# A change to a kernel

A Trainium2 kernel in raw Bass. Each change is traced through the code before it is run; then its result is given, and at the end why.

## The inputs

From the reference program:

~~~python
D_MODEL = 1024
BATCH = 1
SEQ = 512
DEPTH = 1
HEAD_DIM = 64
MIX_WIDTH = D_MODEL
NSA_WIDTH = MIX_WIDTH // 2
DSA_WIDTH = MIX_WIDTH - NSA_WIDTH
NSA_HEADS = NSA_WIDTH // HEAD_DIM
NSA_KV_HEADS = 2
NSA_KV_W = NSA_KV_HEADS * HEAD_DIM
DSA_HEADS = DSA_WIDTH // HEAD_DIM
DSA_KV_HEADS = 2
DSA_KV_W = DSA_KV_HEADS * HEAD_DIM
IDX_HEADS = 4
IDX_DIM = 64
CMP_BLOCK = 32
CMP_STRIDE = 16
CMP_HIDDEN = 256
SEL_BLOCK = 64
SEL_TOPN = 16
WINDOW = 512
DSA_TOPK_MAX = 256
ROPE_THETA = 10000.0
EPS = 1e-6
Q_BLOCK = 128
SEL_Q_BLOCK = 64
NEG = -1e30
FORCE = 1e6
ATTN_SCALE = HEAD_DIM ** -0.5
IN_WIDTHS = (NSA_WIDTH, NSA_KV_W, NSA_KV_W, NSA_KV_W, NSA_KV_W, NSA_KV_W, NSA_KV_W,
             3 * NSA_HEADS, NSA_WIDTH,
             DSA_WIDTH, DSA_KV_W, DSA_KV_W, IDX_HEADS * IDX_DIM, IDX_DIM, IDX_HEADS, DSA_WIDTH)
IN_COLS = sum(IN_WIDTHS)
DEPTH_2 = 2
CTX_LEN = 256
GRID_W = 64
N_MOD = 9
GROUP_W = 256
MIX_W = 4 * GROUP_W
FNET_HEADS = 4
FNET_HD = GROUP_W // FNET_HEADS
def setup_inputs(seed=0):
    out = dict(first_inputs(seed))
    for name, value in second_inputs(seed + 1).items():
        if name != "x":
            out[name + "_2"] = value
    return out
def setup_inputs(seed=0):
    import zlib
    import numpy as np
    out = dict(_drawn_inputs(seed))
    spreads = {}
    factors = {'norm_gain': 8.0,
     'nsa_q_gain': 8.0,
     'nsa_kc_gain': 30.849,
     'nsa_ks_gain': 8.0,
     'nsa_kw_gain': 8.0,
     'cmp_pe_k': 8.0,
     'cmp_k_b1': 29.246,
     'cmp_pe_v': 11.666,
     'cmp_v_b1': 64.0,
     'dsa_q_gain': 8.0,
     'dsa_k_gain': 8.0,
     'ctx_2': 200.0,
     'c_ctx_2': 66.968,
     'g_q_2': 200.0,
     'w_uq_2': 23.048,
     'g_kv_2': 200.0,
     'g_sgu_2': 200.0,
     'b_sgu_2': 200.0,
     's_pool_2': 175.488,
     'g_ffn2_2': 115.296,
     'b_ada_2': 5.333,
     'g_ffn1_2': 8.0,
     'w13_ffn1_2': 5.049,
     'w2_ffn1_2': 5.227,
     'g_mix_2': 19.602,
     'w_fnet_2': 64.0,
     'w_sgu_2': 3.789,
     'w_pool_2': 3.756,
     'w_ukv_2': 8.0}
    for name, (base, spread) in spreads.items():
        noise = np.random.default_rng([zlib.crc32(name.encode()), seed]).standard_normal(out[name].shape)
        drawn = base * np.exp(spread * noise) if base else spread * noise
        out[name] = jnp.asarray(drawn.astype(out[name].dtype))
    for name, factor in factors.items():
        out[name] = (out[name] * factor).astype(out[name].dtype)
    return out
~~~

## The kernel

This version passes the check below. Parts that the changes do not touch are left out, as marked.

~~~python
from contextlib import ExitStack, contextmanager
from itertools import count
import concourse.bass as bass
from concourse import mybir
P = 128
SERIAL = count()
F32 = mybir.dt.float32
F32R = mybir.dt.float32r
ALU = mybir.AluOpType
ACT = mybir.ActivationFunctionType
AX_X = mybir.AxisListType.X
D = 1024
KT = D // P
SEQ = 512
QT = SEQ // P
HD = 64
HEADS = 8
GROUPS = 2
PER_GROUP = HEADS // GROUPS
# ... lines 20 to 22 left out
CMP_PAD = 32
# ... lines 24 to 36 left out
ROW_COLS = _at - 3 * P
ROFF = {n: a - 3 * P for n, a in ROFF.items()}
COL_TILES = [("kc", 0), ("vc", 0), ("qi", 0), ("qi", 2), ("ki", 0), ("ks", 0), ("kw", 0), ("k_d", 0)]
# ... lines 40 to 45 left out
KEY_AT = dict(ks=0, kw=2, k_d=4)
KI_AT, N_KEYS = 6, 7
# ... lines 48 to 51 left out
N_ROT = _at
SCALE = HD ** -0.5
EPS = 1e-6
NEG = -2.0 ** 100
# ... lines 56 to 58 left out
TOK = SEQ + CTX
TT = TOK // P
N_MOD = 9
LAYERS = 2
FF = 2816
FT = FF // P
GW = 256
MH = 4
# ... lines 67 to 79 left out
    def __init__(self, sem, n=0):
        self.sem, self.n = sem, n
class Chain:
# ... lines 83 to 94 left out
    def link(self, ins):
        self.wait(self.mark(ins))
# ... lines 97 to 100 left out
    def sb(self, name, shape, dt=F32):
        return self.ctx.enter_context(self.nc.sbuf_tensor(name, shape, dt))
# ... lines 103 to 114 left out
    def __init__(self, c, sb=None):
# ... lines 116 to 121 left out
        self.rounded = c.tally("w_rounded").sem
# ... lines 123 to 132 left out
        for dst, src in parts:
# ... lines 134 to 151 left out
    c.ident = c.sb("ident", [P, P])
# ... lines 153 to 157 left out
    c.PS = c.ctx.enter_context(nc.psum_tensor("PS", [P, 8, 512], F32))
# ... lines 159 to 173 left out
    def __init__(self, c, sb, n, tag, made=False):
# ... lines 175 to 182 left out
        first, self.made = not self.made, True
# ... lines 184 to 189 left out
    def __init__(self, c, sb, spans, gains, shifts, tag, sq=None):
# ... lines 191 to 263 left out
        self.rounded = c.tally("x_rounded")
# ... lines 265 to 309 left out
def project_rows(c, ring, x, w, col0, n_cols, tiles, out, after=None, beside=None, share=None):
# ... lines 311 to 314 left out
    done = 2 if ring.ahead else 0
# ... lines 316 to 321 left out
    def bank(s, j):
        if first_use:
            return c.PS[:, 4 * (s % 2) + j, 0:256]
        return c.PS[:, 4 * (s % 2) + j // 2, (j % 2) * 256:(j % 2) * 256 + 256]
    with nc.Block() as block:
# ... lines 327 to 390 left out
        def _(pe):
            def products_of(i, k, js):
# ... lines 393 to 395 left out
                for j in js:
                    tok = slice(ts[j] * P, (ts[j] + 1) * P)
# ... lines 398 to 430 left out
def load_first(c, ring, x, dram, after):
    nc = c.nc
    loaded = [c.tally(f"lf_loaded{t}").sem for t in range(QT)]
    gain_in, squared, rooted, scaled, turned, rounded, split = (
        c.tally("lf_" + n).sem for n in ("gain_in", "squared", "rooted", "scaled", "turned", "rounded", "split"))
    with scope(nc) as sb:
        room = c.hT.rearrange("p k n -> p (k n)")
        rows, gain, sq = room[:, 0:QT * D].rearrange("p (t n) -> p t n", t=QT), room[:, QT * D:QT * D + D], room[:, QT * D + D:QT * D + 2 * D]
# ... lines 439 to 497 left out
def project_first(c, sb, ring, x, T, Q, KK, KL, Vx, rows, dram):
# ... lines 499 to 510 left out
    turned, stacked, split_done, key_ones = (c.tally("fp_" + n).sem for n in ("turned", "stacked", "split_done", "key_ones"))
    room = c.hT.rearrange("p k n -> p (k n)")
    X, XS = (room[:, i * 4 * SEQ:(i + 1) * 4 * SEQ].rearrange("p (q n) -> p q n", q=4) for i in range(2))
# ... lines 514 to 530 left out
    with nc.Block() as block:
# ... lines 532 to 547 left out
        def _(act):
            def stack(i):
                for n in tiles(i, rotated):
# ... lines 551 to 553 left out
                    if name in HEAD_AT:
                        at = HEAD_AT[name] + h
# ... lines 556 to 599 left out
        def _(dve):
# ... lines 601 to 627 left out
            def split(i):
                for n in tiles(i, rotated):
# ... lines 630 to 632 left out
                    if name in HEAD_AT:
                        at = HEAD_AT[name] + h
# ... lines 635 to 638 left out
                    else:
                        for g in range(GROUPS):
                            half, at = slice(g * HD, (g + 1) * HD), KEY_AT[name] + g
# ... lines 642 to 657 left out
        def _(pe):
# ... lines 659 to 665 left out
            def rows_of(i, t):
# ... lines 667 to 669 left out
                tok = slice(t * P, (t + 1) * P)
# ... lines 671 to 696 left out
def compress(c, T, KKc, KLc, Vc, dram, share):
    nc = c.nc
    w_in, small_in = c.tally("cmp_w_in"), c.tally("cmp_small_in")
    shifted, added = c.tally("cmp_shifted"), c.tally("cmp_added")
# ... lines 701 to 704 left out
    with scope(nc) as sb:
# ... lines 706 to 712 left out
        S = room[:, 0:4 * SEQ].rearrange("p (i g n) -> p i g n", i=2, g=GROUPS)
# ... lines 714 to 719 left out
        with nc.Block() as block:
# ... lines 721 to 741 left out
            def _(pe):
                pe.wait_ge(added.sem, 5)
# ... lines 744 to 765 left out
            def _(act):
# ... lines 767 to 776 left out
                nc.scalar.activation(kraw[:].rearrange("p g d -> p (g d)"), c.PS[0:CMP_PAD, 4, 0:GROUPS * HD],
                                     ACT.Copy).then_inc(silu_done.sem, 1)
                act.wait_ge(summed.sem, 1)
                nc.scalar.activation(rt[:], ss[:], ACT.Sqrt, bias=c.eps[0:CMP_PAD], scale=1.0 / HD).then_inc(rooted.sem, 1)
                act.wait_ge(kturned.sem, 1)
                nc.scalar.activation(KKc[:].rearrange("p g c -> p (g c)"), c.PS[:, 6, 0:GROUPS * CMP_PAD], ACT.Copy).then_inc(kmoved.sem, 1)
            @block.vector
            def _(dve):
                ch = c.dve.on(dve)
                nc.vector.memset(G, 0.0).then_inc(added.sem, 1)
# ... lines 787 to 789 left out
                dve.wait_ge(added.sem, 1)
                dve.wait_ge(small_in.sem, 16 * 8)
                dve.wait_ge(shifted.sem, 16 * 8)
                for i in range(2):
                    for g in range(GROUPS):
# ... lines 795 to 800 left out
                        last.then_inc(added.sem, 1)
# ... lines 802 to 804 left out
                nc.vector.reduce_sum(ss[:], sq[:], AX_X).then_inc(summed.sem, 1)
# ... lines 806 to 810 left out
                for a in range(2):
                    lo, hi = a * 32, a * 32 + 32
                    last = nc.vector.tensor_tensor(B[:, :, lo:hi], kraw[:, :, 32 - lo:64 - lo],
                                                   sin[:, None, lo:hi].to_broadcast([CMP_PAD, GROUPS, 32]), ALU.mult)
                ch.link(last)
                for a in range(2):
                    last = nc.vector.tensor_tensor(R2[:, :, a, :], A[:], B[:], ALU.add)
                last.then_inc(normed.sem, 1)
                dve.wait_ge(out_done.sem, 2)
                nc.vector.tensor_scalar(Vc[0:CMP_PAD, :, 0:HD], c.PS[0:CMP_PAD, 5, 0:GROUPS * HD].rearrange("p (g d) -> p g d", g=GROUPS),
                                        valid[:], None, ALU.mult)
# ... lines 822 to 828 stand in the diff
    with scope(nc) as sb:
        R = sb("ix_r", [P, 2, SEQ])
        wi = sb("ix_w", [P, QT, IDX_HEADS])
# ... lines 832 to 838 stand in the diff
                    if n >= 4:
                        pe.wait_ge(relu.sem, n - 3)
                    keys = (t + 1) * P
                    tok = slice(t * P, (t + 1) * P)
                    half = slice(HD * (h % 2), HD * (h % 2) + HD)
                    q = HEAD_AT["qi"] + h
                    nc.tensor.matmul(c.PS[:, n % 4, 0:keys], Q[:, q, tok], KK[:, KI_AT, 0:keys], start=True, stop=False)
                    nc.tensor.matmul(c.PS[:, n % 4, 0:keys], Q[half, q, tok], KL[half, KI_AT, 0:keys], start=False, stop=True
                                     ).then_inc(scored.sem, 1)
            @block.scalar
            def _(act):
                for n, (t, h) in enumerate(items):
                    act.wait_ge(scored.sem, n + 1)
                    if n >= 2:
                        act.wait_ge(added.sem, n - 1)
                    keys = (t + 1) * P
                    nc.scalar.activation(R[:, n % 2, 0:keys], c.PS[:, n % 4, 0:keys], ACT.Relu, scale=HD ** -0.5).then_inc(relu.sem, 1)
            @block.vector
# ... lines 857 to 863 stand in the diff
                    prev = tri[:, SEQ - keys:SEQ] if h == 0 else dst
                    dve.wait_ge(relu.sem, n + 1)
                    if h > 0:
                        dve.wait_ge(added.sem, n)
                    nc.vector.scalar_tensor_tensor(dst, R[:, n % 2, 0:keys], wi[:, t, h:h + 1], prev, ALU.mult,
                                                   ALU.add).then_inc(added.sem, 1)
class FirstUnit:
    def __init__(self, t, branch):
        self.t, self.branch = t, branch
        self.tiles = 1 if branch == "cmp" else t + 1
        self.keys = CMP_PAD if branch == "cmp" else (t + 1) * P
# ... lines 875 to 899 stand in the diff
    top = sb("top", [P, 8])
    first, row_first = [0], [0]
    for u in units:
# ... lines 903 to 931 stand in the diff
        def _(pe):
# ... lines 933 to 953 stand in the diff
                u = units[i]
                tok = slice(u.t * P, (u.t + 1) * P)
                heads = slice(u.head0 + PER_GROUP * g, u.head0 + PER_GROUP * (g + 1))
                keys = slice(0, CMP_PAD) if u.branch == "cmp" else slice(kt * P, (kt + 1) * P)
                k_hi, k_lo = (KKc[:, g, keys], KLc[0:68, g, keys]) if u.branch == "cmp" else (KK[:, u.kv + g, keys], KL[0:68, u.kv + g, keys])
                out = c.PS[0:CMP_PAD if u.branch == "cmp" else P, 2 + n % 2, :]
                if n >= 2:
                    pe.wait_ge(expd, n - 1)
# ... lines 962 to 968 stand in the diff
                elif u.branch == "dsa" and u.t > 0:
                    if g == 0 and kt == 0:
                        pe.wait_ge(picked, u.t)
                    mask = chosen_mask[:, sc_at[u.t] + kt * P:sc_at[u.t] + (kt + 1) * P]
                elif kt == u.t:
                    mask = trir[:]
                nc.tensor.matmul(out, k_hi, Q[:, heads, tok], start=True, stop=False)
                if mask is not None:
                    nc.tensor.matmul(out, mask, identr[:, None, :].to_broadcast([P, PER_GROUP, P]), start=False, stop=False)
                nc.tensor.matmul(out, k_lo, QR[0:68, i % 3, PER_GROUP * g:PER_GROUP * (g + 1), :], start=False, stop=True).then_inc(scored, 1)
            def weigh(n):
                i, g, kt = items[n]
                u = units[i]
                pe.wait_ge(expd, n + 1)
                if kt == 0 and i >= 1:
                    pe.wait_ge(kept, GROUPS * (i - 1) + g + 1)
                if u.branch == "cmp":
                    e, v = E[0:CMP_PAD, n % 3, :], Vc[0:CMP_PAD, g, :]
                else:
                    e, v = E[:, n % 3, :], Vx[:, kt, u.kv + g, :]
                nc.tensor.matmul(c.PS[0:66, 4 + g, :], v, e, start=(kt == 0), stop=(kt == u.tiles - 1)).then_inc(weighed, 1)
            def back(i):
# ... lines 991 to 1004 stand in the diff
                score(n)
# ... lines 1006 to 1019 stand in the diff
        def _(act):
            def copy_q(i):
                u = units[i]
                tok = slice(u.t * P, (u.t + 1) * P)
                if i >= 3:
                    act.wait_ge(scored, first[i - 2])
                for half in range(2):
                    last = nc.scalar.activation(QR[0:HD, i % 3, half:HEADS:2, :], Q[half * HD:(half + 1) * HD, u.head0 + half:u.head0 + HEADS:2, tok].bitcast(F32),
                                                ACT.Copy)
                last.then_inc(copied, 1)
            def move(i):
# ... lines 1031 to 1038 stand in the diff
                k = CMP_PAD if u.branch == "cmp" else P
                act.wait_ge(scored, n + 1)
                if n >= 3:
                    act.wait_ge(weighed, n - 2)
                nc.scalar.activation(E[0:k, n % 3, :], c.PS[0:k, 2 + n % 2, :], ACT.Exp, scale=SCALE).then_inc(expd, 1)
            def keep(i, g):
                act.wait_ge(weighed, last_item(i, g) + 1)
# ... lines 1046 to 1052 stand in the diff
            nc.scalar.activation(gates[:], rows[:, :, ROFF["gate"]:ROFF["gate"] + 3 * HEADS], ACT.Sigmoid).then_inc(gated, 1)
            for t in range(QT):
                z = rows[:, t, ROFF["z_n"]:ROFF["z_n"] + D]
                nc.scalar.activation(z, z, ACT.Silu).then_inc(z_ready, 1)
            for i in range(2):
                copy_q(i)
                move(i)
            for n, (i, g, kt) in enumerate(items):
                exp(n)
                if n == first[i] and i >= 1:
                    keep(i - 1, 1)
                if n == last_item(i, 0) + 1:
                    keep(i, 0)
                if n == first[i] and i + 2 < n_units:
                    copy_q(i + 2)
                    move(i + 2)
            keep(n_units - 1, 1)
        @block.gpsimd
        def _(pool):
            steps = [0]
            def done(ins):
                ins.then_inc(added, 1)
# ... lines 1075 to 1081 stand in the diff
                    pool.wait_ge(added, steps[0])
                for g in range(GROUPS):
                    last = nc.gpsimd.tensor_tensor(QR[64:68, i % 3, PER_GROUP * g:PER_GROUP * (g + 1), :],
                                                   Rv[64:68, i % 2, g, None, :].to_broadcast([4, PER_GROUP, P]),
                                                   negeye[64:68, :, None].to_broadcast([4, PER_GROUP, P]), ALU.mult)
                last.then_inc(spread, 1)
                pool.wait_ge(spread, i + 1)
            def add(i):
                u = units[i]
                if u.branch == "cmp":
                    return
                pool.wait_ge(finished, i + 1)
                pool.wait_ge(z_ready, QT)
                at, z_at = (512, ROFF["z_d"]) if u.branch == "dsa" else (0, ROFF["z_n"])
                dst, z = O[:, u.t, at:at + 512], rows[:, u.t, z_at:z_at + 512]
# ... lines 1097 to 1099 left out
                else:
                    done(nc.gpsimd.tensor_tensor(dst, dst, new, ALU.add))
                    pool.wait_ge(added, steps[0])
                if u.branch == "win":
                    done(nc.gpsimd.tensor_tensor(dst, dst, z, ALU.mult))
            for i in range(2):
                spread_max(i)
            for i in range(n_units):
                if i + 2 < n_units:
                    spread_max(i + 2)
                if i >= 1:
                    add(i - 1)
            add(n_units - 1)
# ... lines 1113 to 1138 stand in the diff
                ch.link(nc.vector.max(top[:], s))
                ch.link(nc.vector.match_replace(s, top[:], s, TAKEN))
                if r == TOPK // 8 - 1:
                    nc.vector.tensor_scalar(chosen_mask[:, sc_at[t]:sc_at[t] + (t + 1) * P], s, TAKEN_LIMIT, NEG,
                                            ALU.is_ge, ALU.mult).then_inc(picked, 1)
            def finish(i):
                u = units[i]
                dve.wait_ge(backed, i + 1)
                ps = c.PS[:, 6:8, 0:4 * 66].rearrange("p g (h d) -> p g h d", h=PER_GROUP)
                f = co[:, i % 2, :].rearrange("p (g h) -> p g h", g=GROUPS)
                ch.link(nc.vector.reciprocal(f, ps[:, :, :, HD]))
                if u.gate is not None:
                    if i == 0:
                        dve.wait_ge(gated, 1)
                    gate = gates[:, u.t].rearrange("p (g h b) -> p g h b", g=GROUPS, b=3)[:, :, :, u.gate]
                    ch.link(nc.vector.tensor_tensor(f, f, gate, ALU.mult))
                if u.branch == "cmp":
                    dst = O[:, u.t, 0:512].rearrange("p (g h d) -> p g h d", g=GROUPS, h=PER_GROUP)
                else:
                    if i >= 2:
                        dve.wait_ge(added, adds[i - 2])
                    dst = tmp[:, i % 2].rearrange("p (g h) d -> p g h d", g=GROUPS)
                for g in range(GROUPS):
                    last = nc.vector.tensor_tensor(dst[:, g], ps[:, g, :, 0:HD], f[:, g, :, None].to_broadcast([P, PER_GROUP, HD]), ALU.mult)
                last.then_inc(finished, 1)
            adds = []
# ... lines 1165 to 1187 stand in the diff
    def __init__(self, q, k, v, mask, group, at, scale, needs=0):
        self.q, self.k, self.v, self.mask, self.group, self.at, self.scale = q, k, v, mask, group, at, scale
        self.needs = needs
        self.keys = P * len(v)
        self.pieces = [(a, min(4, len(v) - a)) for a in range(0, len(v), 4)]
def attend(c, sb, tag, units, s_banks, pt_banks, out_banks, finish, between=None, chosen=None, share=None):
    nc = c.nc
    names = ["scored", "masked", "expd", "turned", "weighed", "drained"]
    scored, masked, expd, turned, weighed, drained = (c.tally("at_" + x) for x in names)
    b = {t: t.n for t in (scored, masked, expd, turned, weighed, drained)}
    moved = [c.tally("at_moved_even"), c.tally("at_moved_odd")]
    bm = [t.n for t in moved]
    most = max(u.keys for u in units)
    S = sb("at_s_" + tag, [P, 2, most])
# ... lines 1202 to 1205 left out
    first = [0]
# ... lines 1207 to 1212 left out
    with nc.Block() as block:
# ... lines 1214 to 1219 left out
        def _(pe):
            def score(i):
# ... lines 1222 to 1227 left out
                last.then_inc(scored.sem, 1)
            def turn(p):
                i, a, n = pieces[p]
                pe.wait_ge(expd.sem, b[expd] + i + 1)
                if p >= NPT:
                    pe.wait_ge(moved[(p - NPT) % 2].sem, bm[(p - NPT) % 2] + (p - NPT) // 2 + 1)
# ... lines 1234 to 1236 left out
                last.then_inc(turned.sem, 1)
            def weigh(p):
                i, a, n = pieces[p]
                u = units[i]
                pe.wait_ge(moved[p % 2].sem, bm[p % 2] + p // 2 + 1)
# ... lines 1242 to 1244 left out
                bank = out_banks[u.group % n_out]
# ... lines 1246 to 1249 left out
                last.then_inc(weighed.sem, 1)
# ... lines 1251 to 1286 left out
        def _(dve):
            ch = c.dve.on(dve)
            def mask(i):
# ... lines 1290 to 1335 left out
def project_cols(c, ring, x, w, tiles, spans, drain, after=None, wide=None, refill=None):
# ... lines 1337 to 1340 left out
    done = 2 if ring.ahead else 0
# ... lines 1342 to 1346 left out
    def ps(s, j, n, width):
# ... lines 1348 to 1430 left out
def turn_rows(c, tiles, n_tok_tiles, out, ring=None, refill=None):
    nc = c.nc
    turned, rounded, split = c.tally("tr_turned"), c.tally("tr_rounded"), c.tally("tr_split")
    b = {t: t.n for t in (turned, rounded, split)}
    items = [(j, a, min(a + 4, n_tok_tiles)) for j in range(len(tiles)) for a in range(0, n_tok_tiles, 4)]
    with nc.Block() as block:
# ... lines 1437 to 1450 left out
        def _(act):
            for n, (j, a, e) in enumerate(items):
                dst = out(j, a * P, e * P)
# ... lines 1454 to 1459 left out
        def _(dve):
            for n, (j, a, e) in enumerate(items):
                dst = out(j, a * P, e * P)
# ... lines 1463 to 1476 left out
class Ada:
# ... lines 1478 to 1486 left out
        self.silu_done, self.done = c.tally("cond_silu").sem, c.tally("ada_done").sem
        self.loaded = [c.tally(f"ada_loaded{i}").sem for i in range(self.SLOTS)]
        self.at = 0
        self.stages = 0
    def load_small(self, sp):
        for dst, src in self.small:
            sp.dma_start(dst, src).then_inc(self.small_in, 16)
class AdaShare:
    def __init__(self, ada, s, bufs, product, shares, finish, earlier=None):
# ... lines 1496 to 1499 left out
        self.first = ada.at
# ... lines 1501 to 1511 left out
    def load(self, sp, i):
        ada = self.ada
        for n in self.of(i):
            if n >= ada.SLOTS:
                sp.wait_ge(ada.done, n - ada.SLOTS + 1)
            sp.dma_start(self.bufs[n % ada.SLOTS], ada.w[n]).then_inc(ada.loaded[n % ada.SLOTS], 16)
    def vector(self, dve, ch, i):
        ada, nc = self.ada, self.ada.nc
        for n in self.of(i):
# ... lines 1521 to 1524 left out
            if n > self.first:
                dve.wait_ge(ada.done, n)
# ... lines 1527 to 1531 left out
            dot.then_inc(ada.done, 1)
    def finish(self, dve, ch, some=None):
# ... lines 1534 to 1538 left out
        dve.wait_ge(ada.done, max(l * N_MOD * KT + (m + 1) * KT for l, m in which))
        mods = [(l, v, m) for l, m in which for v in range(2)]
        at = lambda l, v, m: ada.c.mod[:, l, v, m * KT:(m + 1) * KT]
# ... lines 1542 to 1551 left out
def first_block(c, dram):
    nc = c.nc
    O = c.hT.rearrange("p k n -> p (k n)")[:, 0:QT * D].rearrange("p (t n) -> p t n", t=QT)
    with scope(nc) as sb1:
        rows = sb1("first_rows", [P, QT, ROW_COLS])
        Vx = sb1("first_v", [P, QT, 6, 66])
        T = sb1("cmp_t", [P, 2, SEQ])
        Q, KK, KL = sb1("Q", [P, N_ROT, SEQ], F32R), sb1("KK", [P, N_KEYS, SEQ], F32R), sb1("KL", [P, N_KEYS, SEQ], F32R)
        with scope(nc) as sb:
            ring = Ring(c, sb)
            x = Operand(c, sb, SEQ, "b1", made=True)
            load_first(c, ring, x, dram, first_step(ring, dram["w_in"]))
            project_first(c, sb, ring, x, T, Q, KK, KL, Vx, rows, dram)
        with scope(nc) as sb2:
            KKc, KLc = sb2("KKc", [P, GROUPS, CMP_PAD], F32R), sb2("KLc", [P, GROUPS, CMP_PAD], F32R)
            Vc = sb2("Vc", [CMP_PAD, GROUPS, 66])
            s_c, room = sb2("ada_s", [P, 2, D]), sb2("ada_room", [P, 3, D])
            share = AdaShare(c.ada, s_c, [room[:, 0], room[:, 1]], room[:, 2], [2] * 8, [(0, 0), (0, 1)])
            compress(c, T, KKc, KLc, Vc, dram, share)
# ... lines 1571 to 1579 stand in the diff
        self.rows = sb("refill", [P, 2, TT, 2 * P])
        self.src = [dram["x"].rearrange("(t p) n -> p t n", p=P), dram["ctx"].rearrange("(t p) n -> p t n", p=P)]
        self.loaded = [c.tally(f"rf_loaded{i}").sem for i in range(2)]
        self.turned, self.moved = c.tally("rf_turned").sem, c.tally("rf_moved").sem
    def load(self, sp, i):
        if i >= 2:
            sp.wait_ge(self.turned, 3 * (i - 1))
        for src, a, e in ((self.src[0], 0, QT), (self.src[1], QT, TT)):
            sp.dma_start(self.rows[:, i % 2, a:e, :], src[:, :, i * 2 * P:(i + 1) * 2 * P]).then_inc(self.loaded[i % 2], 16)
    def items(self, i):
        out = [(0, [(0, t, t) for t in range(QT)]), (1, [(1, t, t) for t in range(QT)]),
               (2, [(j, QT + t, 2 * j + t) for j in range(2) for t in range(2)])]
        return [(3 * i + q, blocks) for q, blocks in out]
    def bank(self, n):
        return self.c.PS[:, 2 * (n % 4) + 1, :]
    def tensor(self, pe, i, s):
        pe.wait_ge(self.loaded[i % 2], 32 * (i // 2 + 1))
        for n, blocks in self.items(i):
            if n >= 4:
                pe.wait_ge(self.moved, n - 3)
# ... lines 1600 to 1602 left out
            last.then_inc(self.turned, 1)
    def scalar(self, act, i):
        for n, blocks in self.items(i):
            act.wait_ge(self.turned, n + 1)
            q = n % 3
            if q < 2:
                dst, src = self.c.hT[:, 2 * i + q, 0:SEQ], self.bank(n)
            else:
                dst, src = self.c.hT[:, 2 * i:2 * i + 2, SEQ:TOK], self.bank(n).rearrange("p (j n) -> p j n", j=2)
            self.c.nc.scalar.activation(dst, src, ACT.Copy).then_inc(self.moved, 1)
    def wait(self, dve, i):
        dve.wait_ge(self.moved, 3 * i + 3)
def first_out(c, ring, dram, after):
    nc = c.nc
    O = c.hT.rearrange("p k n -> p (k n)")[:, 0:QT * D].rearrange("p (t n) -> p t n", t=QT)
    with scope(nc) as sb:
# ... lines 1619 to 1623 left out
        def drain(dve, ch, d, n, ps):
            return nc.vector.tensor_tensor(c.hT[:, d, 0:SEQ], ps, c.hT[:, d, 0:SEQ], ALU.add)
        project_cols(c, ring, x, dram["w_out"], ALL_TILES, [(0, SEQ)], drain, after, refill=refill)
# ... lines 1627 to 1632 left out
class Deferred(Operand):
# ... lines 1634 to 1639 left out
        self.ready, self.rounded = c.tally("x_ready"), c.tally("x_rounded")
        self.squared, self.added = c.tally("n_squared"), c.tally("n_added")
# ... lines 1642 to 1647 left out
    def scalar(self, act, meanwhile):
# ... lines 1649 to 1651 left out
        for k in range(KT):
            for (a, e), g in zip(self.spans, self.gains):
                last = nc.scalar.activation(self.hi[:, k, a:e], self.c.hT[:, k, a:e], ACT.Identity, scale=g[:, k:k + 1])
            last.then_inc(self.rounded.sem, 1)
        meanwhile()
        for k in range(KT):
            if k >= 4:
                act.wait_ge(self.added.sem, b[self.added] + k - 4)
# ... lines 1660 to 1693 left out
def ffn(c, sb, ring, x, w13, w2, gates, spans, tag, after=None, shares=None, finish=(), soon=None):
# ... lines 1695 to 1729 left out
    share = None
    if shares:
        room = x.sq.rearrange("p a n -> p (a n)")
        share = AdaShare(c.ada, sb("ada_s", [P, 2, D]), [room[:, 0:D], room[:, D:2 * D]], room[:, 2 * D:3 * D], shares, finish)
# ... lines 1734 to 1894 left out
        for dst, src in self.pairs:
# ... lines 1896 to 1900 left out
REST_TILES = [(OFF_F, P), (OFF_F + P, P), (OFF_P, P), (OFF_P + P, P)]
ALL_TILES = [(d * P, P) for d in range(KT)]
def mix_layer(c, ring, l, dram, after):
    nc = c.nc
    last = l == LAYERS - 1
# ... lines 1906 to 1909 left out
    with scope(nc) as sbm:
        mixf = sbm("mixf", [P, KT, n_out])
        with scope(nc) as sbo:
# ... lines 1913 to 1917 left out
            rows = sbo("sgu_rows", [P, TT, 2 * GW])
# ... lines 1919 to 1922 left out
            with scope(nc) as sbx:
# ... lines 1924 to 1926 left out
                kv = kv_tiles(dram, l)
# ... lines 1928 to 1957 left out
class Latent:
    SIZE = 4 * MH * QKW + 2 * MH * 64 + 2 * SEQ
    def __init__(self, c, l, room, dram):
        n = 2 * MH * QKW
        at = [0, n, 2 * n, 2 * n + 2 * MH * 64, 2 * n + 2 * MH * 64 + SEQ]
# ... lines 1963 to 1982 left out
        for rows, y, spans, rank, gain, sq, inv, banks in self.jobs:
# ... lines 1984 to 1987 left out
        for rows, y, spans, rank, gain, sq, inv, banks in self.jobs:
# ... lines 1989 to 1995 left out
        for m, (rows, y, spans, rank, gain, sq, inv, banks) in enumerate(self.jobs):
# ... lines 1997 to 2003 left out
        for m, (rows, y, spans, rank, gain, sq, inv, banks) in enumerate(self.jobs):
# ... lines 2005 to 2014 left out
def attention_mixer(c, l, spans, cqT, ckvT, krT, mixf, dram, gt, latent):
    nc = c.nc
    n_out = spans[-1][1]
    with scope(nc) as sb:
# ... lines 2019 to 2034 left out
        with scope(nc) as tmp:
# ... lines 2036 to 2039 left out
            with nc.Block() as block:
# ... lines 2041 to 2044 left out
                def _(pe):
                    loads.wait(pe)
                    for i, (what, h, n, a, e) in enumerate(items):
                        if i >= 6:
                            pe.wait_ge(taken.sem, t0 + i - 5)
                        bank = c.PS[:, i % 6, :]
# ... lines 2051 to 2065 left out
                def _(dve):
# ... lines 2067 to 2073 left out
                    for i, (what, h, n, a, e) in enumerate(items):
                        bank = c.PS[:, i % 6, :]
# ... lines 2076 to 2094 left out
        units, groups = [], []
# ... lines 2096 to 2173 left out
        self.S = [sb("pool_s%d" % w, [P, 2 if w < 8 else 1, ZL]) for w in (2, 4, 8, 16)]
# ... lines 2175 to 2190 left out
        for i, S in enumerate(self.S):
# ... lines 2192 to 2228 left out
        self.c, self.n_tt, self.rows, self.mixf = c, n_tt, rows, mixf
# ... lines 2230 to 2296 left out
def finish_output(c, dram, out):
    nc = c.nc
    g_in, stored = c.tally("final_gain_in"), c.tally("stored")
    squared, paired, summed, rooted, scaled, turned = (c.tally("o_" + x) for x in ("squared", "paired", "summed", "rooted", "scaled", "turned"))
    moved = [c.tally("o_moved_even"), c.tally("o_moved_odd")]
    items = [(half, t) for half in range(2) for t in range(QT)]
    with scope(nc) as sb:
# ... lines 2304 to 2306 left out
        rows = sb("o_rows", [P, QT, D])
# ... lines 2308 to 2418 left out
    cmp_neg = np.where(seen, 0.0, NEG)
    cmp_neg[:, N_CMP:] = -2.0 ** 97
    neg_eye = np.zeros((P, PER_GROUP))
    neg_eye[HD:HD + 4] = -np.eye(4)
    cmp_valid = (np.arange(CMP_PAD) < N_CMP)[:, None]
    tri = np.zeros((P, SEQ), f)
# ... lines 2425 to 2444 left out
        for at, length in zip(Z_AT, (SEQ, CTX)):
# ... lines 2446 to 2471 left out
    first = [OFF[n] + h * HD + np.arange(P) % (HD if n == "ki" else P) for n, h in COL_TILES]
# ... lines 2473 to 2501 left out
    dram = {n[3:-5]: nc.dram_tensor(n, a.shape, F32, kind="ExternalInput").ap() for n, a in arrays.items()}
# ... lines 2503 to 2506 left out
~~~

## The check

Each version is built for the chip and then run in the instruction-level simulator with its race detector on. The run must end, and the outputs must be finite and agree with the reference within bounds. A version can fail by a data race, a semaphore race, a deadlock, NaN or inf, wrong values, a read of memory that it has not written, or a refusal by the build. The simulator fills memory that was never written with NaN and refuses most reads of bytes that still belong to an earlier tile. The race detector takes semaphore waits and drains, with what follows from them, as order. Queue order serves between TensorE's matmuls and transposes, except in the row-tile case below; on another engine it does not order a compute instruction's write after an earlier compute instruction's read, whatever the distance. It also counts as data races, when nothing orders them, two engines on one PSUM bank and 32-partition quadrant, reads included; two matmuls from different row tiles of one tiling mode into one bank and quadrant; and two Pool instructions in which different Q7 cores both read or both write the same 16 partitions, the cores being counted from each operand's start partition. A wait on an engine's compute instruction covers its earlier compute instructions. Most reads of SBUF or PSUM bytes last written under another tensor's name are refused, padding included.

## Change 1, to the kernel above

~~~diff
--- before.py
+++ after.py
@@ -822,7 +822,7 @@
                 dve.wait_ge(kmoved.sem, 1)
                 ch.link(nc.vector.tensor_tensor(KLc[0:HD].rearrange("p g c -> p (g c)"), c.PS[0:HD, 6, 0:GROUPS * CMP_PAD],
                                                 KKc[0:HD].rearrange("p g c -> p (g c)").bitcast(F32), ALU.subtract))
-def index_scores(c, rows, Q, KK, KL, scores, tri, sc_at, dram):
+def index_scores(c, rows, Q, KK, KL, scores, tri, tabs, sc_at, dram):
     nc = c.nc
     tri_in, scored, relu, added = (c.tally("ix_" + x) for x in ("tri_in", "scored", "relu", "added"))
     items = [(t, h) for t in range(1, QT) for h in range(IDX_HEADS)]
@@ -832,7 +832,8 @@
         with nc.Block() as block:
             @block.sync
             def _(sp):
-                sp.dma_start(tri[:], dram["tri"]).then_inc(tri_in.sem, 16)
+                for dst, name in ((tri, "tri"), (tabs[0], "neg_eye"), (tabs[1], "cmp_neg")):
+                    sp.dma_start(dst[:], dram[name]).then_inc(tri_in.sem, 16)
             @block.tensor
             def _(pe):
                 for n, (t, h) in enumerate(items):
@@ -857,7 +858,7 @@
             def _(dve):
                 ch = c.dve.on(dve)
                 ch.link(nc.vector.tensor_scalar(wi[:], rows[:, :, ROFF["wi"]:ROFF["wi"] + IDX_HEADS], IDX_HEADS ** -0.5, None, ALU.mult))
-                dve.wait_ge(tri_in.sem, 16)
+                dve.wait_ge(tri_in.sem, 48)
                 for n, (t, h) in enumerate(items):
                     keys = (t + 1) * P
                     dst = scores[:, sc_at[t]:sc_at[t] + keys]
@@ -875,25 +876,25 @@
         self.head0 = HEAD_AT["q_d"] if branch == "dsa" else HEAD_AT["q_n"]
         self.kv = dict(cmp=None, sel=0, win=2, dsa=4)[branch]
         self.gate = dict(cmp=0, sel=1, win=2, dsa=None)[branch]
-        self.row_items = 1 if branch == "cmp" else HEADS
-def attend_first(c, sb, rows, O, Q, KK, KL, KKc, KLc, Vx, Vc, scores, sc_at, tri, dram, share):
+        self.per_row = HEADS if branch == "cmp" else min(PER_GROUP, 512 // self.keys)
+        self.row_items = HEADS // self.per_row
+def attend_first(c, sb, rows, O, Q, KK, KL, KKc, KLc, Vx, Vc, scores, sc_at, tri, tabs, dram, share):
     nc = c.nc
     units = [FirstUnit(t, b) for t in range(QT - 1, -1, -1) for b in ("cmp", "sel", "win")] + [FirstUnit(t, "dsa") for t in range(QT)]
     n_units = len(units)
     rounds_at = [3, 8, 8, 2, 6, 6, 2, 4, 4, 1, 2, 2]
     rounds = [(t, r) for t in range(1, QT) for r in range(TOPK // 8)]
-    names = ("rowed", "maxed", "turned", "moved", "copied", "spread", "scored", "expd", "weighed", "kept", "backed", "finished", "added", "tabs", "rounded", "gated", "z_ready", "picked")
-    rowed, maxed, turned, moved, copied, spread, scored, expd, weighed, kept, backed, finished, added, tabs, rounded, gated, z_ready, picked = (
+    names = ("rowed", "maxed", "turned", "moved", "copied", "spread", "scored", "expd", "weighed", "kept", "backed", "finished", "added", "rounded", "gated", "z_ready", "picked")
+    rowed, maxed, turned, moved, copied, spread, scored, expd, weighed, kept, backed, finished, added, rounded, gated, z_ready, picked = (
         c.tally("af_" + x).sem for x in names)
     QR = sb("qr", [P, 3, HEADS, P], F32R)
     Rv = sb("row_max_t", [P, 2, GROUPS, P])
     Mx = sb("row_max", [P, 3, GROUPS, 68])
     E = sb("exp_t", [P, 3, 512])
     OT = sb("o_turned", [66, GROUPS, 512])
-    Sc = sb("cmp_rows", [P, HEADS, CMP_PAD])
-    negeye = sb("neg_eye", [P, PER_GROUP])
+    negeye, cneg = tabs
     identr, trir = sb("ident_r", [P, P], F32R), sb("tri_r", [P, P], F32R)
-    cneg, cnegr = sb("cmp_neg", [P, QT, CMP_PAD]), sb("cmp_neg_r", [P, QT, CMP_PAD], F32R)
+    cnegr = sb("cmp_neg_r", [P, QT, CMP_PAD], F32R)
     chosen_mask = sb("chosen", [P, 9 * P], F32R)
     gates = sb("gates", [P, QT, 3 * HEADS])
     co, tmp = sb("co", [P, 2, HEADS]), sb("o_tmp", [P, 2, HEADS, HD])
@@ -903,29 +904,14 @@
         first.append(first[-1] + GROUPS * u.tiles)
         row_first.append(row_first[-1] + u.row_items)
     items = [(i, g, kt) for i, u in enumerate(units) for g in range(GROUPS) for kt in range(u.tiles)]
-    rows_of = [[("row", i, j) for j in range(u.row_items)] for i, u in enumerate(units)] + 3 * [[]]
-    order = rows_of[0] + rows_of[1] + [("max", 0, 0)] + rows_of[2] + [("max", 1, 0)]
-    for i in range(n_units - 2):
-        order += [("max", i + 2, 0)] + rows_of[i + 3]
-    place = {x: n for n, x in enumerate(order)}
-    def bank(kind, i, j=0):
-        return place[kind, i, j] % 2
-    def wait_bank(pe, kind, i, j=0):
-        n = place[kind, i, j]
-        if n < 2:
-            return
-        what, ip, jp = order[n - 2]
-        if what == "row":
-            pe.wait_ge(maxed, row_first[ip] + jp + 1)
-        else:
-            pe.wait_ge(moved, ip + 1)
+    def wait_bank(pe, n):
+        if n >= 2:
+            pe.wait_ge(maxed, n - 1)
     def last_item(i, g):
         return first[i] + (g + 1) * units[i].tiles - 1
     with nc.Block() as block:
         @block.sync
         def _(sp):
-            sp.dma_start(negeye[:], dram["neg_eye"]).then_inc(tabs, 16)
-            sp.dma_start(cneg[:], dram["cmp_neg"]).then_inc(tabs, 16)
             ring = Ring(c)
             ring.load_ahead(sp, c.step, cols_step(ring, dram["w_out"], ALL_TILES))
         @block.tensor
@@ -933,21 +919,32 @@
             def row(i, j):
                 u = units[i]
                 tok = slice(u.t * P, (u.t + 1) * P)
-                wait_bank(pe, "row", i, j)
-                b = bank("row", i, j)
+                n = row_first[i] + j
+                wait_bank(pe, n)
+                heads = range(j * u.per_row, (j + 1) * u.per_row)
+                ps = c.PS[:, n % 2, 0:u.per_row * u.keys].rearrange("p (h k) -> p h k", h=u.per_row)
+                for at, h in enumerate(heads):
+                    keys = KKc[:, h // PER_GROUP, :] if u.branch == "cmp" else KK[:, u.kv + h // PER_GROUP, 0:u.keys]
+                    nc.tensor.matmul(ps[:, at, :], Q[:, u.head0 + h, tok], keys, start=(at == 0), stop=False, skip_group_check=True)
                 if u.branch == "cmp":
-                    for h in range(HEADS):
-                        last = nc.tensor.matmul(c.PS[:, b, h * CMP_PAD:(h + 1) * CMP_PAD], Q[:, u.head0 + h, tok], KKc[:, h // PER_GROUP, :],
-                                                start=True, stop=True)
+                    out, mask = ps, cnegr[:, u.t, None, :].to_broadcast([P, HEADS, CMP_PAD])
+                elif u.branch == "dsa" and u.t > 0:
+                    if j == 0:
+                        pe.wait_ge(picked, u.t)
+                    out, mask = ps[:, 0, :], chosen_mask[:, sc_at[u.t]:sc_at[u.t] + u.keys]
+                    if u.per_row > 1:
+                        out, mask = ps, mask[:, None, :].to_broadcast([P, u.per_row, u.keys])
                 else:
-                    last = nc.tensor.matmul(c.PS[:, b, 0:u.keys], Q[:, u.head0 + j, tok], KK[:, u.kv + j // PER_GROUP, 0:u.keys],
-                                            start=True, stop=True)
-                last.then_inc(rowed, 1)
+                    out, mask = ps[:, :, u.t * P:], trir[:, None, :].to_broadcast([P, u.per_row, P])
+                nc.tensor.matmul(out, identr[:], mask, start=False, stop=True, skip_group_check=True).then_inc(rowed, 1)
             def turn(i):
-                wait_bank(pe, "max", i)
                 pe.wait_ge(maxed, row_first[i + 1])
+                if i >= 1:
+                    pe.wait_ge(moved, i)
+                if i >= 4:
+                    pe.wait_ge(finished, i - 3)
                 for g in range(GROUPS):
-                    last = nc.tensor.transpose(c.PS[0:68, bank("max", i), g * P:(g + 1) * P], Mx[:, i % 3, g, :], c.ident[:])
+                    last = nc.tensor.transpose(c.PS[0:68, 6 + g, 3 * P:4 * P], Mx[:, i % 3, g, :], c.ident[:])
                 last.then_inc(turned, 1)
             def score(n):
                 i, g, kt = items[n]
@@ -962,7 +959,6 @@
                 if g == 0 and kt == 0:
                     pe.wait_ge(copied, i + 1)
                     pe.wait_ge(spread, i + 1)
-                    pe.wait_ge(rounded, 1)
                 mask = None
                 if u.branch == "cmp":
                     mask = cnegr[:, u.t, :]
@@ -991,14 +987,16 @@
                 pe.wait_ge(kept, GROUPS * (i + 1))
                 if i >= 1:
                     pe.wait_ge(finished, i)
+                pe.wait_ge(moved, min(i + 4, n_units))
                 for g in range(GROUPS):
                     for h in range(PER_GROUP):
                         last = nc.tensor.transpose(c.PS[:, 6 + g, h * 66:(h + 1) * 66], OT[:, g, h * P:(h + 1) * P], c.ident[0:66, 0:66])
                 last.then_inc(backed, 1)
+            pe.wait_ge(rounded, 1)
             for i in range(3):
                 for j in range(units[i].row_items):
                     row(i, j)
-                    nc.tensor.matmul(c.PS[:, 4 + j % 4, 0:P], c.ident[:], c.ident[:], start=True, stop=True)
+                    nc.tensor.matmul(c.PS[:, 4 + j % 2, 0:P], c.ident[:], c.ident[:], start=True, stop=True)
                 if i >= 1:
                     turn(i - 1)
             for n, (i, g, kt) in enumerate(items):
@@ -1006,14 +1004,14 @@
                 if n >= 1:
                     weigh(n - 1)
                 m, last = n - first[i], first[i + 1] - first[i]
-                if m == 1 and i >= 1:
-                    back(i - 1)
                 if m == 0 and i + 2 < n_units:
                     turn(i + 2)
                 if i + 3 < n_units:
                     k = units[i + 3].row_items
                     for j in range(m * k // last, (m + 1) * k // last):
                         row(i + 3, j)
+                if m == 1 and i >= 1:
+                    back(i - 1)
             weigh(len(items) - 1)
             back(n_units - 1)
         @block.scalar
@@ -1031,8 +1029,7 @@
                 act.wait_ge(turned, i + 1)
                 if i >= 2:
                     act.wait_ge(spread, i - 1)
-                nc.scalar.activation(Rv[64:68, i % 2, :, :], c.PS[64:68, bank("max", i), 0:GROUPS * P].rearrange("p (g q) -> p g q", g=GROUPS),
-                                     ACT.Copy).then_inc(moved, 1)
+                nc.scalar.activation(Rv[64:68, i % 2, :, :], c.PS[64:68, 6:8, 3 * P:4 * P], ACT.Copy).then_inc(moved, 1)
             def exp(n):
                 i, g, kt = items[n]
                 u = units[i]
@@ -1046,7 +1043,6 @@
                 if i >= 1:
                     act.wait_ge(backed, i)
                 nc.scalar.activation(OT[:, g, :], c.PS[0:66, 4 + g, :], ACT.Copy).then_inc(kept, 1)
-            act.wait_ge(tabs, 32)
             nc.scalar.activation(identr[:], c.ident[:], ACT.Copy)
             nc.scalar.activation(trir[:], tri[:, SEQ - P:SEQ], ACT.Copy)
             nc.scalar.activation(cnegr[:], cneg[:], ACT.Copy).then_inc(rounded, 1)
@@ -1075,7 +1071,6 @@
                 steps[0] += 1
             def spread_max(i):
                 pool.wait_ge(moved, i + 1)
-                pool.wait_ge(tabs, 32)
                 if i >= 3:
                     pool.wait_ge(scored, first[i - 2])
                 if steps[0]:
@@ -1113,26 +1108,22 @@
         @block.vector
         def _(dve):
             ch = c.dve.on(dve)
-            def maxes(i, some=None):
+            def maxes(i, some=None, after={}):
                 u = units[i]
                 if i >= 3:
                     dve.wait_ge(turned, i - 2)
                 for j in some or range(u.row_items):
-                    dve.wait_ge(rowed, row_first[i] + j + 1)
-                    ps = c.PS[:, bank("row", i, j), 0:u.keys]
+                    n = row_first[i] + j
+                    dve.wait_ge(rowed, n + 1)
+                    ps = c.PS[:, n % 2, 0:u.per_row * u.keys].rearrange("p (h k) -> p h k", h=u.per_row)
                     if u.branch == "cmp":
-                        ps = c.PS[:, bank("row", i, j), 0:HEADS * CMP_PAD].rearrange("p (h c) -> p h c", h=HEADS)
-                        ch.link(nc.vector.tensor_tensor(Sc[:], ps, cneg[:, u.t, None, :].to_broadcast([P, HEADS, CMP_PAD]), ALU.add))
-                        nc.vector.reduce_max(Mx[:, i % 3, :, 64:68], Sc[:].rearrange("p (g h) c -> p g h c", g=GROUPS), AX_X).then_inc(maxed, 1)
-                        continue
-                    if u.branch == "dsa" and u.t > 0:
-                        if j == 0:
-                            dve.wait_ge(picked, u.t)
-                        mask = chosen_mask[:, sc_at[u.t]:sc_at[u.t] + u.keys].bitcast(F32)
+                        ps, dst = ps.rearrange("p (g h) k -> p g h k", g=GROUPS), Mx[:, i % 3, :, 64:68]
                     else:
-                        mask = tri[:, SEQ - u.keys:SEQ]
-                    at = Mx[:, i % 3, j // PER_GROUP, 64 + j % PER_GROUP:65 + j % PER_GROUP]
-                    nc.vector.tensor_tensor_reduce(ps, ps, mask, 1.0, -3e38, ALU.add, ALU.max, at).then_inc(maxed, 1)
+                        h = j * u.per_row
+                        dst = Mx[:, i % 3, h // PER_GROUP, 64 + h % PER_GROUP:64 + h % PER_GROUP + u.per_row]
+                    nc.vector.reduce_max(dst, ps, AX_X).then_inc(maxed, 1)
+                    for m in after.get(j, ()):
+                        topk(m)
             def topk(n):
                 t, r = rounds[n]
                 s = scores[:, sc_at[t]:sc_at[t] + (t + 1) * P]
@@ -1165,23 +1156,25 @@
             for u in units:
                 adds.append((adds[-1] if adds else 0) + dict(cmp=0, sel=1, win=2, dsa=1)[u.branch])
             ch.link(nc.vector.memset(Mx[:], 0.0))
-            dve.wait_ge(tabs, 32)
             for i in range(3):
                 maxes(i)
             done = 0
             for i in range(n_units):
                 k = units[i + 3].row_items if i + 3 < n_units else 0
-                early = k // (first[i + 1] - first[i])
+                early = 2 * k // (first[i + 1] - first[i])
+                mine = list(range(done, done + rounds_at[i])) if i < len(rounds_at) else []
+                done += len(mine)
                 if early:
                     maxes(i + 3, range(early))
                 if i >= 1:
                     finish(i - 1)
-                if k > early:
-                    maxes(i + 3, range(early, k))
-                if i < len(rounds_at):
-                    for n in range(done, done + rounds_at[i]):
-                        topk(n)
-                    done += rounds_at[i]
+                left = range(early, k)
+                after = {j: mine[q * len(mine) // len(left):(q + 1) * len(mine) // len(left)] for q, j in enumerate(left)}
+                if left:
+                    maxes(i + 3, left, after)
+                else:
+                    for m in mine:
+                        topk(m)
             finish(n_units - 1)
             share.finish(dve, ch)
 class Unit:
@@ -1571,9 +1564,10 @@
             tri = sb2("tri_mask", [P, SEQ])
             sc_at = {1: 0, 2: 2 * P, 3: 5 * P}
             scores = sb2("scores", [P, 9 * P])
-            index_scores(c, rows, Q, KK, KL, scores, tri, sc_at, dram)
+            tabs = sb2("neg_eye", [P, PER_GROUP]), sb2("cmp_neg", [P, QT, CMP_PAD])
+            index_scores(c, rows, Q, KK, KL, scores, tri, tabs, sc_at, dram)
             with scope(nc) as sb:
-                attend_first(c, sb, rows, O, Q, KK, KL, KKc, KLc, Vx, Vc, scores, sc_at, tri, dram, share)
+                attend_first(c, sb, rows, O, Q, KK, KL, KKc, KLc, Vx, Vc, scores, sc_at, tri, tabs, dram, share)
 class Refill:
     def __init__(self, c, sb, dram):
         self.c = c
~~~

### Trace

1. The hunks in order.
 - `index_scores`: takes `tabs`; SP now sends three DMAs on `tri_in`, and DVE waits for 48.
 - `FirstUnit`: `per_row`, `row_items`.
 - `attend_first`: loses `Sc`, the semaphore `tabs` and the `order`/`place` tables; `negeye, cneg = tabs`; new `wait_bank(pe, n)`.
 - SP: two DMAs removed.
 - PE `row`: several heads per bank (0/1), mask added by matmul.
 - PE `turn`: moves to banks 6/7, columns 384:512.
 - `score` loses its `rounded` wait, which moves to the PE start; `back` gains a `moved` wait; warm-up matmuls use banks 4/5; `back` goes after the rows.
 - ACT `move` reads banks 6:8; the `tabs` waits of ACT, Pool and DVE go.
 - DVE `maxes` uses `reduce_max`; the loop interleaves `topk`.
 - `first_block` allocates the two tables.

2. Who writes the tables before they are read? `sp.dma_start(dst[:], dram[name]).then_inc(tri_in.sem, 16)` runs for tri, neg_eye and cmp_neg, giving 48, and `dve.wait_ge(tri_in.sem, 48)` needs all three in full. ACT and Pool read `cneg` and `negeye` in the next `nc.Block()`. `trir` is likewise an ACT read of `tri`, whose DMA only DVE awaits, so the order rests on the block end joining the engines after DVE's wait. Both tables are written whole under their own names and live in `sb2`, outside both inner scopes. Space: 16 + 512 bytes move outward and `Sc`'s 1024 bytes go.

3. Shapes of a row. For cmp, keys 32 and `per_row` 8 give 256 columns and one item. At t=0, keys 128, `per_row` 4, two items; t=1, 256, 2, four items; t=2 and t=3, `per_row` 1, eight items. The largest output is 512 fp32, one bank. The destination for t=1, j=3 is h=6, so `Mx[:, s, 1, 66:68]`, two columns against a `[P, 2, 256]` reduction. For cmp the split `p g h k` reduces to `[P, 2, 4]`, which is `64:68`. All match.

4. Do the heads in one bank spoil one another? Only at==0 has `start=True`. The Trainium skill's PSUM page says that such a matmul clears the bits of the whole bank in the written quadrants, and that a later matmul without it overwrites where the bit is clear. Outputs have M=128, so all four quadrants are cleared; head 1 overwrites its own columns. The mask matmul then finds set bits and adds. At t=1 it adds to `ps[:, :, 128:]`, the last 128 columns of each head; the other columns keep their products.

5. Is the mask the right way round? `identr` as stationary gives I.T @ mask, the mask as [query, key], the form `cneg` had in the old row sum. In `score`, the mask is stationary and comes out transposed, agreeing with the same tables. The values 0, -2^100 and -2^97 are powers of two and stay exact in F32R. The operands are all F32R in SBUF, written by ACT or DVE. `pe.wait_ge(rounded, 1)` precedes the first row and covers the three copies, since the increment is on the last. `chosen_mask` is behind `picked`.

6. Bank reuse for rows: row n waits `maxed >= n-1`, the reduction of row n-2, the previous user of bank n%2. DVE issues reductions in global row order and each increments once; cmp also counts one. No ACT read remains on banks 0/1.

7. Banks 6/7 have three users: PE (`turn`, `back`), ACT (`move`), DVE (`finish`). Could ACT's read of partitions 64:68 meet DVE's read of the same bank and quadrant?
 - `back(k)` waits `moved >= min(k+4, n_units)`. The last turn issued before it is `turn(k+3)`, at m=0 of unit k+1. So every issued move is over before `back(k)` writes and before `finish(k)`, which waits `backed`.
 - The next, `turn(k+4)`, at m=0 of unit k+2, waits `finished >= k+1`, that is `finish(k)`.
 - First trips: turns 0 to 3 precede `back(0)`, so `if i >= 4` begins where needed. `turn(4)` waits finished 1.
 - Last: from unit 14 on there is no turn; `back(15)` waits moved 16.
 - `turn(i)` after `move(i-1)`: `moved >= i`. The warm-ups now use banks 4/5 only, which ACT first reads after `weigh`.
 So the three never touch those banks unordered.

8. Does the new `moved` wait make a cycle? At unit i, `back(i-1)` wants `move(i+2)`. ACT reaches it after `exp(first[i])`, `keep(i-1, 1)` and `copy_q(i+2)`; their inputs (score and weigh at m=0, earlier backs) are issued by PE before m=1. `move(i+2)` wants `turn(i+2)` at m=0, which wants `maxes(i+2)` and `finish(i-2)`, both in DVE iteration i-1. The `spread >= i+1` it wants is Pool's `spread_max(i)`, in Pool iteration i-2, behind `add(i-3)`, hence `finish(i-3)`. All lie earlier.

9. Does DVE's order match PE's? PE has issued 2k//last rows of unit i+3 by the end of m=1, before `back(i-1)`; `early = 2 * k // (...)` is that number. Unit 0: last 2, k=1, early 1. Unit 1: last 8, k=8, early 2; `left` is 2..7 with eight topk rounds spread over six. Unit 11: last 2, k=8, early 8, `left` empty, so topk runs after `finish(10)`. DVE frees the banks for the early rows before it waits for `backed`; the later rows follow `back` on PE and `finish` on DVE. `maxes(i+3)` waits `turned >= i+1`, which is older.

10. PE's new `picked` wait: `rounds_at` sums to 48, cumulatively 3, 11, 19, 21, 27, 33, 35, 39, 43, 44, 46, 48. `TOPK` is left out; 48 rounds for three tiles is 16 each. Then t=1 completes in iteration 2, t=2 in iteration 5, t=3 in iteration 11. Rows of dsa t=3 (unit 15) are issued in unit 12. Iteration 11's topk waits only on `finish(10)`, whose `back(10)` is at m=1 of unit 11. The wait can be met.

11. Other removals. Pool's `tabs` wait is replaced by step 2's order. `Mx` slot reuse keeps `turned >= i-2`, and the memset is linked. `topk` keeps its chain links between `max`, `match_replace` and the mask write, wherever it is placed. The old in-place DVE write to PSUM is gone, so a `reduce_max` only reads its bank. `skip_group_check=True` is an argument whose builder lines are not printed; the written bits themselves hold by step 4.

12. Forecast: no fault was found. The riskiest new access is `move`'s ACT read of banks 6:8 beside DVE's `finish`; `pe.wait_ge(moved, min(i + 4, n_units))` with `pe.wait_ge(finished, i - 3)` closes it. The remaining doubt is the check's view of the partly closed groups. The version should pass.

Verdict before the run: it passes the check (chance of passing: 88 in 100).

### Result

The version passed the check. It also gave the right result on a Trainium2 chip.

## Why change 1 passed

A near version failed with a data race:

~~~text
PsumBankConflict: PSUM bank conflict (core 0): PE WRITE(PS) and the earlier Activation READ(PS) both use PSUM bank 6, partitions 64-95, and nothing orders them: the earlier instruction is Activation instruction #117 and engine PE is only synchronized with Activation instructions through #109.
Prior Instruction I-3193 : ACT Activation wait:S[af_turned]>=1 out=[dt.float32@row_max_t_45_set+32768:[[512, 4], [1, 256]]] in=[dt.float32@PS_set+265600:[[4096, 4], [512, 2], [1, 128]], 0, 1, 0] func=ActivationFunctionType.Copy  update:S[af_moved]++1
[cut]
~~~

From that version to this one:

~~~diff
--- before.py
+++ after.py
@@ -997,5 +997,5 @@
                 for j in range(units[i].row_items):
                     row(i, j)
-                    nc.tensor.matmul(c.PS[:, 4 + j % 4, 0:P], c.ident[:], c.ident[:], start=True, stop=True)
+                    nc.tensor.matmul(c.PS[:, 4 + j % 2, 0:P], c.ident[:], c.ident[:], start=True, stop=True)
                 if i >= 1:
                     turn(i - 1)
~~~

The place where it could most easily have broken is the prologue. Banks 6 and 7 now carry `turn`'s transposes, which ACT's `move` reads as `c.PS[64:68, 6:8, 3 * P:4 * P]`. `turn(0)` is issued after unit 1's rows. Unit 2's eight rows follow, each with a warm-up matmul, and PE waits for `moved` only afterwards, in `turn(1)`. The line that keeps it right is `c.PS[:, 4 + j % 2, 0:P]`: the warm-ups stay in banks 4 and 5.

In the near version `4 + j % 4` reaches bank 6 at j=2 and bank 7 at j=3. Its message names a PE write and an earlier ACT read of bank 6, partitions 64-95, with wait `S[af_turned]>=1`: that is `move(0)`, instruction #117, while PE is synchronized only through #109. The PE instruction is not named, but the two versions differ only in the warm-ups' bank, and unit 1's warm-ups precede `turn(0)`; so it is a warm-up of unit 2 in bank 6, which j=2 reaches first. Columns 0:128 and 384:512 do not overlap. The deciding rule counts bank and 32-partition quadrant, as the message does; the Trainium skill's PSUM page says the same of the chip.

In the main loop the waits of `turn`, `pe.wait_ge(moved, i)` and `pe.wait_ge(finished, i - 3)`, and those of `back`, `pe.wait_ge(finished, i)` and `pe.wait_ge(moved, min(i + 4, n_units))`, keep PE, ACT and DVE apart on these banks.

The trace in hindsight. The forecast was right. Step 7 decided it, with the warm-ups' banks and the `moved` and `finished` counts.

Step 4's "At t=1 it adds to `ps[:, :, 128:]`" holds for sel and win only: the dsa unit at t=1 adds `chosen_mask` over all 256 columns of each head, which is still correct. Step 8 is false in "behind `add(i-3)`, hence `finish(i-3)`": Pool iteration i-2 runs `spread_max(i)` before `add(i-3)`, so it stands behind `add(i-4)`; the no-cycle conclusion holds. Step 10's "waits only on `finish(10)`" omits `maxes(14, range(8))`, which precedes it on DVE in iteration 11; its rows are issued in unit 11, so the wait can still be met.

Step 2 rested on the block end joining the engines, step 10 on an inferred `TOPK`, and step 11 left the builder's handling of `skip_group_check` open. The pass, on the simulator and on the chip, settles that the check accepts the flag and the partly closed groups.

To carry over. When a PSUM hand-off between engines moves to other banks, list every instruction that writes those banks and every other engine's read of them, warm-up matmuls with unused results included, and check that each is ordered with the new reader by bank and quadrant, whatever the columns.
